# A change to a kernel

A Trainium2 kernel in Tile. Each change is traced through the code before it is run; then its result is given, and at the end why.

## The inputs

From the reference program:

~~~python
D_MODEL = 1024
BATCH = 1
SEQ = 512
DEPTH = 2
GRID_W = 64
CTX_LEN = 256
N_EVEN = (DEPTH + 1) // 2
N_ODD = DEPTH // 2
D_FF = 2816
N_MOD = 9
EPS = 1e-6
NEG_INF = -1e30
GM_CHUNK = 128
GM_GROUPS = 4
GM_WIDTH = D_MODEL // 2
GM_GROUP_CH = GM_WIDTH // GM_GROUPS
HEAD_DIM = 64
N_Q_HEADS = (D_MODEL // 2) // HEAD_DIM
N_KV_HEADS = 2
Q_PER_KV = N_Q_HEADS // N_KV_HEADS
WINDOW = 128
ATT_BLOCK = 128
ROPE_BASE = 10000.0
Q_WIDTH = N_Q_HEADS * HEAD_DIM
KV_WIDTH = N_KV_HEADS * HEAD_DIM
KV_START = 2 * GM_WIDTH + Q_WIDTH
EVEN_IN = KV_START + 2 * KV_WIDTH
EVEN_MIX = GM_WIDTH + Q_WIDTH
RNN_WIDTH = D_MODEL
RG_HEADS = 4
RG_BLOCK = RNN_WIDTH // RG_HEADS
CONV_W = 4
CONV_LEFT = 1
RG_C = 8.0
ODD_IN = 2 * RNN_WIDTH
kernel_name = "hybrid_gmlp_swa_rglru_prefix_dit"
_drawn_inputs = setup_inputs
def setup_inputs(seed: int = 0) -> dict:
    key = jax.random.key(seed)
    ks = jax.random.split(key, 32)
    f32 = jnp.float32
    n = lambda k, s, sc: jax.random.normal(k, s, f32) * sc
    a_init = jax.random.uniform(ks[25], (N_ODD, 2, RNN_WIDTH), f32, 0.9, 0.999)
    return {
        "x": n(ks[0], (BATCH, SEQ, D_MODEL), 1.0),
        "c": n(ks[1], (BATCH, D_MODEL), 1.0),
        "ctx": n(ks[2], (BATCH, CTX_LEN, D_MODEL), 1.0),
        "c_ctx": n(ks[3], (D_MODEL,), 1.0),
        "ada_w": n(ks[4], (DEPTH, D_MODEL, N_MOD * D_MODEL), 0.5 * D_MODEL ** -0.5),
        "ada_b": n(ks[5], (DEPTH, N_MOD * D_MODEL), 0.02),
        "norm_g": 1.0 + n(ks[6], (DEPTH, 3, D_MODEL), 0.02),
        "ffn_w_gate": n(ks[7], (DEPTH, 2, D_MODEL, D_FF), D_MODEL ** -0.5),
        "ffn_w_up": n(ks[8], (DEPTH, 2, D_MODEL, D_FF), D_MODEL ** -0.5),
        "ffn_w_down": n(ks[9], (DEPTH, 2, D_FF, D_MODEL), D_FF ** -0.5),
        "ev_w_in": n(ks[10], (N_EVEN, D_MODEL, EVEN_IN), D_MODEL ** -0.5),
        "ev_w_out": n(ks[11], (N_EVEN, EVEN_MIX, D_MODEL), EVEN_MIX ** -0.5),
        "gm_norm_g": 1.0 + n(ks[12], (N_EVEN, GM_WIDTH), 0.02),
        "gm_ws": n(ks[13], (N_EVEN, GM_GROUPS, GM_CHUNK, GM_CHUNK), GM_CHUNK ** -0.5),
        "gm_bs": 1.0 + n(ks[14], (N_EVEN, GM_GROUPS, GM_CHUNK), 0.02),
        "attn_sink": n(ks[15], (N_EVEN, N_Q_HEADS), 1.0),
        "od_w_in": n(ks[16], (N_ODD, D_MODEL, ODD_IN), D_MODEL ** -0.5),
        "od_w_out": n(ks[17], (N_ODD, RNN_WIDTH, D_MODEL), RNN_WIDTH ** -0.5),
        "conv_w": n(ks[18], (N_ODD, CONV_W, RNN_WIDTH), CONV_W ** -0.5),
        "conv_b": n(ks[19], (N_ODD, RNN_WIDTH), 0.02),
        "rg_wa": n(ks[20], (N_ODD, 2, RG_HEADS, RG_BLOCK, RG_BLOCK), RG_BLOCK ** -0.5),
        "rg_ba": n(ks[21], (N_ODD, 2, RNN_WIDTH), 0.02),
        "rg_wx": n(ks[22], (N_ODD, 2, RG_HEADS, RG_BLOCK, RG_BLOCK), RG_BLOCK ** -0.5),
        "rg_bx": n(ks[23], (N_ODD, 2, RNN_WIDTH), 0.02),
        "rg_lambda": jnp.log(a_init) - jnp.log1p(-a_init),
        "final_norm_g": 1.0 + n(ks[24], (D_MODEL,), 0.02),
    }
def setup_inputs(seed=0):
    import zlib
    import numpy as np
    out = dict(_drawn_inputs(seed))
    spreads = {}
    factors = {'norm_g': 4.906,
     'gm_norm_g': 25.884,
     'gm_bs': 28.88,
     'attn_sink': 8.0,
     'conv_b': 9.182,
     'rg_ba': 46.929,
     'rg_bx': 33.872,
     'final_norm_g': 8.032}
    for name, (base, spread) in spreads.items():
        noise = np.random.default_rng([zlib.crc32(name.encode()), seed]).standard_normal(out[name].shape)
        drawn = base * np.exp(spread * noise) if base else spread * noise
        out[name] = __import__('jax').numpy.asarray(drawn.astype(out[name].dtype))
    for name, factor in factors.items():
        out[name] = (out[name] * factor).astype(out[name].dtype)
    return out
~~~

## The kernel

This version passes the check below. Parts that the changes do not touch are left out, as marked.

~~~python
import heapq
import itertools
import math
from contextlib import ExitStack
import numpy as np
import concourse.bass as bass
import concourse.tile as tile
from concourse import mybir
from concourse._compat import with_exitstack
F32 = mybir.dt.float32
F32R = mybir.dt.float32r
BF16 = mybir.dt.bfloat16
# ... lines 13 to 15 left out
PSUM = bass.MemoryType.PSUM
# ... lines 17 to 20 left out
NCTX = 256
NX = 512
NT = NCTX + NX
# ... lines 24 to 26 left out
TA, TB = (0, 384), (384, 768)
# ... lines 28 to 59 left out
class Clock:
# ... lines 61 to 63 left out
        self.seq = itertools.count()
    def at(self, dt, fn):
        heapq.heappush(self.heap, (self.t + dt, next(self.seq), fn))
    def tick(self):
        while self.heap and self.heap[0][0] <= self.t:
            heapq.heappop(self.heap)[2]()
@with_exitstack
def hybrid_kernel(ctx: ExitStack, tc: tile.TileContext, a: dict, out: bass.AP):
    nc = tc.nc
    pe, act, dve, pool, sp = nc.tensor, nc.scalar, nc.vector, nc.gpsimd, nc.sync
    clk = Clock()
    const = ctx.enter_context(tc.tile_pool(name="const", bufs=1))
    xp = ctx.enter_context(tc.tile_pool(name="xp", bufs=2))
    hp = ctx.enter_context(tc.tile_pool(name="hp", bufs=1))
# ... lines 78 to 86 stand in the diff
    def mm(o, w, x, start, stop, passes=1, again=False):
        pe.matmul(o, w, x, start=start, stop=stop, skip_group_check=again)
        n = 1
        for s in x.shape[1:]:
            n *= s
        clk.t += max(n, 230) / 2.4 + 13.5 if passes == 1 else passes * max(n, 128) / 2.4 + 2.5
    def mm3(o, w, x, start, stop, again=False):
        mm(o, w[0], x[0], start, False, again=again)
        mm(o, w[0], x[1], False, False, again=again)
        mm(o, w[1], x[0], False, stop, again=again)
        clk.tick()
    def split(hi, lo, src, src_hi=None):
        act.activation(hi, src if src_hi is None else src_hi, AF.Copy)
        dve.tensor_tensor(lo, src, hi.bitcast(F32), op=ALU.subtract)
# ... lines 101 to 103 left out
    def rsqrt(v, y, n, scale, where, e=pool):
        s = const.tile([128, 12], F32, tag="rs_" + where, name="rs_" + where)
        m, q = s[:, 0:n], s[:, 4:4 + n]
        dve.tensor_scalar(m, v, scale, EPS, op0=ALU.mult, op1=ALU.add)
        dve.tensor_scalar(q.bitcast(U32), m.bitcast(U32), 1, None, op0=ALU.logical_shift_right)
        dve.tensor_scalar(y.bitcast(U32), q.bitcast(U32), -1.0, float(0x5F3759DF), op0=ALU.mult, op1=ALU.add)
        for _ in range(3):
# ... lines 111 to 118 left out
    def gelu2(dst, x, n):
        t = temp("gelu")[:, 0:n]
        act.activation(t, x, AF.Square)
        dve.scalar_tensor_tensor(t, t, 1.0 / 0.044715, x, op0=ALU.add, op1=ALU.mult)
        act.activation(t, t, AF.Tanh, scale=0.044715 * math.sqrt(2.0 / math.pi))
        dve.scalar_tensor_tensor(dst, t, 1.0, x, op0=ALU.add, op1=ALU.mult)
    order = []
    def slot(name="w"):
        return wp.tile([128, 1024], F32R, tag="w", name=name)
    class Chunk:
# ... lines 129 to 134 left out
        def load(self):
            self.raw = rp.tile([128, 2048], F32, tag="raw", name="raw")
            view = self.raw[:, :self.nk * self.nc].rearrange("p (k c) -> p k c", k=self.nk)
            for dst, src in self.parts:
                sp.dma_start(out=dst(view), in_=src)
        def prep(self):
            n = self.nk * self.nc // 512
            tiles = []
            for i in range(n + 1):
                if i < n:
                    stream["used"] += 1
                    tiles.append(slot())
                    act.activation(tiles[i][:, 0:512], self.raw[:, i * 512:i * 512 + 512], AF.Copy)
                if i > 0:
                    t = tiles[i - 1]
                    dve.tensor_tensor(t[:, 512:1024], self.raw[:, i * 512 - 512:i * 512], t[:, 0:512].bitcast(F32), op=ALU.subtract)
                    self.made[i - 1] = t
                self.wants = i + 1 < n
                if i < n:
                    yield
        def w(self, k, c0, c1):
            p, o = divmod(k * self.nc, 512)
            return self.made[p][:, o + c0:o + c1], self.made[p][:, 512 + o + c0:512 + o + c1]
    class Seven(Chunk):
        step = SEVEN_STEP
        def prep(self):
            v = self.raw.rearrange("p (k c) -> p k c", k=8)
            a11, a21, a12, a22 = v[:, 0:4, 0:128], v[:, 0:4, 128:256], v[:, 4:8, 0:128], v[:, 4:8, 128:256]
            s3 = temp("s3").rearrange("p (k c) -> p k c", k=4)
            src = {7: s3, 1: a11, 6: a11, 5: a21, 2: a12, 4: a22, 3: a12}
            def halves_of(key):
                return [self.made_[key][:, o:o + 512].rearrange("p (k c) -> p k c", k=4) for o in (0, 512)]
            def low(key):
                h, l = halves_of(key)
                dve.tensor_tensor(l, src[key], h.bitcast(F32), op=ALU.subtract)
# ... lines 170 to 176 stand in the diff
                    dve.tensor_tensor(s3, a11, a21, op=ALU.add)
                elif key == 6:
                    dve.tensor_tensor(a21, a21, a22, op=ALU.add)
                    low(before)
                    before = None
                    dve.tensor_tensor(a11, a21, a11, op=ALU.add)
                elif key == 3:
                    dve.tensor_tensor(a12, a11, a12, op=ALU.add)
                act.activation(halves_of(key)[0], src[key], AF.Copy)
                if before is not None:
                    low(before)
                before = key
                self.wants = key != 3
                yield
# ... lines 191 to 196 left out
    def step():
# ... lines 198 to 204 left out
        if next(stream["job"], "over") == "over":
# ... lines 206 to 209 left out
    def beat():
        stream["beating"] = step()
        if stream["beating"]:
            clk.at(order[min(stream["prepped"], len(order) - 1)].step, beat)
    def pump():
        load_ahead()
        if not stream["beating"]:
            stream["beating"] = True
            clk.at(0.0, beat)
# ... lines 219 to 222 left out
    def need(c, key=None):
        load_ahead()
        while (order.index(c) >= stream["prepped"]) if key is None else (key not in c.made):
            assert step(), f"a chunk is used before it is there {stream} {order.index(c)}"
    def cols(src, c0, n):
        return [(lambda v: v, src[:, c0:c0 + n].rearrange("(k p) c -> p k c", p=128))]
    ffn_plan = {}
    for l in range(2):
        for j in range(2):
# ... lines 232 to 246 left out
            if l == 0:
# ... lines 248 to 250 left out
                for i in range(2):
                    cq.append(Chunk(8, 256, [
                        ((lambda v, q=q: v[:, :, q * 64:(q + 1) * 64]),
                         w[:, 1024 + h * 64:1024 + h * 64 + 64].rearrange("(k p) c -> p k c", p=128))
                        for q, h in enumerate((2 * i, 4 + 2 * i, 2 * i + 1, 5 + 2 * i))
# ... lines 256 to 288 left out
    sp.dma_start(out=ident, in_=a["k_ident"])
    rows = []
    def row_load(name, *parts):
        t = temp(name)
        r = 0
        for src, l, n in parts:
            ap = a[src] if l is None else a[src][l:l + 1]
# ... lines 296 to 300 left out
    def columns(*which):
        for i in which:
            t, n, v = rows[i]
            ps = bank()
# ... lines 305 to 307 left out
    ada_stack = ctx.enter_context(ExitStack())
    adap = ada_stack.enter_context(tc.tile_pool(name="adap", bufs=2))
    start = ExitStack()
    sap = start.enter_context(tc.tile_pool(name="start", bufs=4))
    first_w = []
    first_left = [(cc, m) for cc in range(4) for m in (1, 0)]
    def first_load():
        if first_left:
            cc, m = first_left.pop(0)
            w = sap.tile([128, 8, 256], F32, tag="w", name="fw")
            for k in range(0, 8, 4):
                sp.dma_start(out=w[:, k:k + 4], in_=a["ada_w"][0, k * 128:k * 128 + 512, m * 1024 + cc * 256:m * 1024 + cc * 256 + 256]
# ... lines 320 to 324 left out
    stage = []
    def stage_load(i):
        stage.append(wp.tile([128, 1024], F32, tag="w", name="stage"))
        src = a["ctx"][0] if i < 2 else a["x"][0, NCTX * (i // 2 - 1):]
        sp.dma_start(out=stage[i], in_=src[i % 2 * 128:i % 2 * 128 + 128])
    for i in range(3):
        stage_load(i)
    first_load()
    first_load()
    for i in range(3, 6):
        stage_load(i)
    first_load()
    first_load()
# ... lines 338 to 351 stand in the diff
    ada_load(0)
    ada_load(1)
    quarters = adap.tile([128, 128], F32, name="quarters", bufs=1)
    dve.tensor_reduce(quarters[:, 0:32], ident.rearrange("p (q c) -> p c q", q=4), axis=mybir.AxisListType.X, op=ALU.add)
    dve.tensor_copy(quarters[:, 32:128].rearrange("p (q c) -> p q c", q=3), quarters[:, 0:32].unsqueeze(1).to_broadcast([128, 3, 32]))
    columns(0)
    cs = adap.tile([128, 8, 32], F32, name="cs", bufs=1)
    dve.memset(cs, 0.0)
    for v in range(2):
        act.activation(cs[:, :, v], rows[0][2][:, 8 * v:8 * v + 8], AF.Silu)
    row_load("a", ("ada_b", 0, 72), ("norm_g", None, 48))
    row_load("c", ("rg_ba", None, 16), ("rg_bx", None, 16), ("rg_lambda", None, 16))
    row_load("b", ("ada_b", 1, 72), ("conv_w", None, 32), ("conv_b", None, 8))
# ... lines 365 to 371 left out
    mods_done = {}
    def with_bias(l, m, kt, src, v0=0, v1=2):
        dve.tensor_tensor(
            mods[l][:, m, kt:kt + 2, v0:v1], src,
            adab[l][:, m * 8 + kt:m * 8 + kt + 2].unsqueeze(2).to_broadcast([128, 2, v1 - v0]), op=ALU.add)
        mods_done[l, m] = mods_done.get((l, m), 0) + 1
    def ada_jobs():
        late = []
        def finish(l, m, nv, red):
            ps = bank()
            mm(ps[:, 0:32 * nv], quarters, red.rearrange("p c v j -> p (c v j)"), True, True, 4)
            src = ps[:, 0:32 * nv].rearrange("p (c v t q) -> p c t v q", c=4, v=nv, t=2)
            for q in range(4):
                r = slice(32 * q, 32 * q + 32)
                dve.tensor_tensor(
                    mods[l][r, m].rearrange("p (c t) v -> p c t v", t=2)[:, :, :, 0:nv], src[r, :, :, :, q],
                    adab[l][r, m * 8:m * 8 + 8].rearrange("p (c t) -> p c t", t=2).unsqueeze(3).to_broadcast([32, 4, 2, nv]), op=ALU.add)
            mods_done[l, m] = 4
        for i, ((l, m, cc), h) in enumerate(ada_halves):
            ada_load(i + 1)
# ... lines 392 to 423 stand in the diff
    def ada_event():
# ... lines 425 to 431 stand in the diff
        return mods[l][:, m]
    H = ([hp.tile([128, NT], F32R, name=f"hhi{k}") for k in range(DK)],
         [hp.tile([128, NT], F32R, name=f"hlo{k}") for k in range(DK)])
    kept = {}
    def saved(l, j):
        if (l, j) not in kept:
            kept[l, j] = dp.tile([128, 8, NT], F32, name=f"kept{l}{j}")
        return kept[l, j]
    class Norm:
        def __init__(self, l, j, c0, c1):
            self.l, self.j, self.c0, self.c1 = l, j, c0, c1
            self.n = c1 - c0
            self.which = f"{c0 // 384}"
# ... lines 445 to 448 left out
        def add(self, k):
            x = X[k // 4][:, k % 4, self.c0:self.c1]
            if self.j != 1 and (self.l, self.j // 2) in SEVEN:
                clk.at(1500.0, lambda: sp.dma_start(out=saved(self.l, self.j // 2)[:, k, self.c0:self.c1], in_=x))
            if k == 0:
                self.ssq = (const.tile([128, 384], F32, tag="ssq", name="ssq") if self.c1 < NT else temp("ssq"))[:, :self.n]
                act.activation(self.ssq, x, AF.Square)
            else:
                t = temp("sq")[:, :self.n]
# ... lines 458 to 464 left out
        def stats(self):
            nt = self.n // 128
            ps = bank()
            for i in range(nt):
                mm(ps[:, i:i + 1], self.ssq[:, i * 128:(i + 1) * 128], ones[:, 0:1], True, True, 4)
# ... lines 470 to 478 left out
        def spread(self):
            self.rb = bank()
            for i in range(self.n // 128):
                mm(self.rb[:, i * 128:(i + 1) * 128], self.r[:, i:i + 1].to_broadcast([128, 128]), ident, True, True, 4)
        def apply(self, k):
            h = self.h[k] = temp("h")[:, :self.n]
            for s, e, v in segs(self.c0, self.c1):
                o = slice(s - self.c0, e - self.c0)
                dve.scalar_tensor_tensor(h[:, o], X[k // 4][:, k % 4, s:e], self.A[:, k, v:v + 1], self.rb[:, o], op0=ALU.mult, op1=ALU.mult)
                act.activation(H[0][k][:, s:e], h[:, o], AF.Identity, bias=self.B[:, k, v:v + 1])
        def halve(self, k):
            h = self.h.pop(k)
            for s, e, v in segs(self.c0, self.c1):
                o = slice(s - self.c0, e - self.c0)
                dve.scalar_tensor_tensor(H[1][k][:, s:e], h[:, o], self.B[:, k, v:v + 1], H[0][k][:, s:e].bitcast(F32),
                                         op0=ALU.add, op1=ALU.subtract)
            self.left -= 1
            if not self.left and self.c1 == NT:
                bg["on"] = not bg["hold"]
        def run(self, after=2500.0):
            self.left = DK
            self.flush()
            clk.at(after, self._stats)
        def _stats(self):
            self.stats()
            self.prep_mod()
            clk.at(3600.0, self._spread)
        def _spread(self):
            self.spread()
            for k in range(DK):
                clk.at(200.0 + 1100.0 * k, lambda k=k: self.apply(k))
                clk.at(1250.0 + 1100.0 * k, lambda k=k: self.halve(k))
    def ready(c1, norms):
        for nrm in norms:
            while nrm.c0 < c1 and nrm.left:
                clk.t = max(clk.t, clk.heap[0][0])
                clk.tick()
# ... lines 516 to 519 left out
    def update(d, c0, c1, ps, g):
        for s, e, v in segs(c0, c1):
            x = X[d // 4][:, d % 4, s:e]
            dve.scalar_tensor_tensor(x, ps[:, s - c0:e - c0], g[:, d, v:v + 1], x, op0=ALU.mult, op1=ALU.add)
    def ffn(l, j, halves, before, nxt, reserve=(), pre={}):
        hi, lo = H
# ... lines 526 to 529 left out
        after = []
        with tc.tile_pool(name=f"ffn{l}{j}", bufs=4) as fp:
            def gate_up(p, spans, G):
# ... lines 533 to 535 left out
                for c0, c1 in spans:
# ... lines 537 to 540 left out
                    for f in (p, p + 1):
                        o = (f - p) * 128
                        made = (c0, f, 0) in pre
                        pg, pu = (pre[c0, f, i] if made else bank("pgu") for i in range(2))
                        for ps, w in ((pg, wg), (pu, wu)):
                            for k in range(0 if made else DK):
                                mm3(ps[:, 0:n], w.w(k, o, o + 128), (hi[k][:, c0:c1], lo[k][:, c0:c1]), k == 0, k == DK - 1)
                            if ps is pg:
                                s = temp("silu")[:, 0:n]
                                act.activation(s, pg[:, 0:n], AF.Silu)
                        g = temp("g")[:, 0:n]
                        dve.tensor_tensor(g, pu[:, 0:n], s, op=ALU.mult)
                        split(G[f][0][:, c0:c1], G[f][1][:, c0:c1], g)
            def down(f0, ng, G, w, c, d, c0, c1):
                if state["gate"] is None:
                    state["gate"] = gates(l, 2 + 6 * j, 0.5)
                ps = bank("pd")
                for f in range(ng):
                    mm3(ps[:, 0:c1 - c0], w.w(f, d * 128, d * 128 + 128),
                        (G[f0 + f][0][:, c0:c1], G[f0 + f][1][:, c0:c1]), f == 0, f == ng - 1)
                if saving and f0 < 18:
                    v = 1 if c1 <= NCTX else 0
                    t = temp("add")[:, 0:c1 - c0]
                    act.activation(t, ps[:, 0:c1 - c0], AF.Copy, scale=state["gate"][:, 4 * c + d, v:v + 1])
                    pool.dma_start(out=saved(l, j)[:, 4 * c + d, c0:c1], in_=t, accum_op=ALU.add)
                else:
                    update(4 * c + d, c0, c1, ps, state["gate"])
            L, R = slice(0, 384), slice(384, 768)
            saving = (l, j) in SEVEN
            F, forms = {}, []
            def whole(t, k, c):
                dve.tensor_tensor(t, hi[k][:, c].bitcast(F32), lo[k][:, c].bitcast(F32), op=ALU.add)
            def form(k):
# ... lines 574 to 577 left out
                p, q, r = (temp("form")[:, 0:384] for _ in range(3))
                whole(p, k, L)
                whole(q, k, R)
                whole(r, k + 4, R)
                dve.tensor_tensor(p, p, q, op=ALU.subtract)
                dve.tensor_tensor(q, q, r, op=ALU.subtract)
# ... lines 584 to 587 left out
            def last_form(k):
                p, q = (temp("form")[:, 0:384] for _ in range(2))
                whole(p, k + 4, L)
                dve.tensor_tensor(q, F[2][0][:, k].bitcast(F32), F[2][1][:, k].bitcast(F32), op=ALU.add)
                dve.tensor_tensor(p, p, q, op=ALU.subtract)
                split(hi[k][:, R], lo[k][:, R], p)
            def plan_forms(fn, apart):
# ... lines 595 to 598 left out
                        forms.remove(job)
                        job()
                for i, job in enumerate(jobs):
                    clk.at(apart * i, lambda job=job: run(job))
            def flush_forms():
                while forms:
                    forms.pop(0)()
            def operand(key, k):
                if key in (1, 2, 3):
                    kk, c = {1: (k, L), 2: (k + 4, L), 3: (k + 4, R)}[key]
                elif key == 4:
                    kk, c = k, R
                else:
# ... lines 612 to 621 stand in the diff
                    if key == 5 and "last" not in F:
                        F["last"] = True
# ... lines 624 to 652 stand in the diff
                    dve.tensor_tensor(t, src, t, op=ALU.mult)
                    split(G[p + f][0][:, c], G[p + f][1][:, c], t)
                seven(gu[p][0], gate)
                seven(gu[p][1], up)
            spans = [(0, NCTX), (NCTX, NT)] if saving else wide
            if saving:
                F3 = fp.tile([128, 8, 384], F32R, name="form3", bufs=1)
            for gi, (f0, ng, dn) in enumerate(steps):
                G = {f: (fp.tile([128, NT], F32R, tag="ghi", name="ghi"), fp.tile([128, NT], F32R, tag="glo", name="glo"))
                     for f in range(f0, f0 + ng)}
# ... lines 663 to 668 stand in the diff
                        done(*gu[p])
                    for c in range(2):
                        need(dn[c])
                        for d in range(4):
                            for c0, c1 in spans:
                                down(f0, ng, G, dn[c], c, d, c0, c1)
                        done(dn[c])
                    continue
# ... lines 677 to 682 stand in the diff
                        for d in range(8):
                            sp.dma_start(out=X[d // 4][:, d % 4, c0:c1], in_=saved(l, j)[:, d, c0:c1])
                else:
                    for p in (f0, f0 + 2):
                        gate_up(p, wide, G)
                        done(*gu[p])
                bg["on"] = False
                stream.update(reserve)
                for c0, c1 in halves:
                    end = c1 == c_hi
                    nrm = nxt(c0, c1)
                    after.append(nrm)
                    for c in range(2):
# ... lines 696 to 703 left out
    def project_out(chunks, halves, gate, nxt):
        after = [nxt(*h) for h in halves]
        for ti, i in ((0, 0), (0, 1), (1, 0), (0, 2), (0, 3), (1, 1), (1, 2), (1, 3)):
# ... lines 707 to 709 left out
            for d in range(2):
                ps = bank("po")
                for k in range(DK):
                    mm3(ps[:, 0:c1 - c0], ch.w(k, d * 128, d * 128 + 128),
                        (H[0][k][:, c0:c1], H[1][k][:, c0:c1]), k == 0, k == DK - 1)
                update(2 * i + d, c0, c1, ps, gate)
# ... lines 716 to 721 left out
    def even_mixer(before):
        hi, lo = H
        xd = dp.tile([128, 8, NT], F32, name="xd")
        with ExitStack() as es:
            ep = es.enter_context(tc.tile_pool(name="even", bufs=1))
            trp = es.enter_context(tc.tile_pool(name="even_tr", bufs=1))
            def tr(tag, bufs):
                return trp.tile([128, 512], F32R, tag=tag, name=tag, bufs=bufs)
            sinkb = ep.tile([128, 8], F32, name="sinkb")
            sp.dma_start(out=sinkb, in_=a["attn_sink"][0].partition_broadcast(128))
            sink8 = ep.tile([128, 8], F32, name="sink8")
            dve.tensor_scalar(sink8, sinkb, 1.0 / SCALE, None, op0=ALU.mult)
            pm = temp("pm")
            sp.dma_start(out=pm[:, 0:128], in_=a["k_perm"])
            sp.dma_start(out=pm[:, 128:384], in_=a["k_masks"].rearrange("p m n -> p (m n)"))
            perm = ep.tile([128, 128], F32R, name="perm")
            act.copy(perm, pm[:, 0:128])
            masks = ep.tile([128, 2, 128], BF16, name="masks")
            act.copy(masks.rearrange("p m n -> p (m n)"), pm[:, 128:384])
            identb = ep.tile([128, 128], BF16, name="identb")
            act.copy(identb, ident)
            gm = ep.tile([128, 4], F32, name="gm")
            sp.dma_start(out=gm, in_=a["gm_norm_g"][0].rearrange("(g p) -> p g", p=128))
            bsB = ep.tile([128, 512], F32, name="bsB")
            sp.dma_start(out=bsB, in_=a["gm_bs"][0].rearrange("g p -> (g p)").partition_broadcast(128))
# ... lines 747 to 749 left out
            wsr = temp("wsr")
            sp.dma_start(out=wsr.rearrange("p (g q) -> p g q", g=4), in_=a["gm_ws"][0].rearrange("g p q -> p g q"))
            for i in range(2):
                sp.dma_start(out=xd[:, 4 * i:4 * i + 4, :], in_=X[i])
            q_tiles = [ep.tile([128, 2, NT], F32, name=f"q{i}") for i in range(2)]
            KV = rp.tile([128, 2, NT], F32, tag="raw", name="kvraw")
            def Q(i):
                return q_tiles[i // 2][:, i % 2]
            def project_in(i, c0, c1):
                ch = (ckv, cq[0], cq[1])[i // 2]
                need(ch)
                ps = bank()
                for k in range(DK):
                    w = ch.w(k, (i % 2) * 128, (i % 2) * 128 + 128)
                    mm3(ps[:, 0:c1 - c0], w, (hi[k][:, c0:c1], lo[k][:, c0:c1]), k == 0, k == DK - 1)
                act.copy(KV[:, i, c0:c1] if i < 2 else Q(i - 2)[:, c0:c1], ps[:, 0:c1 - c0])
            def rope(src):
                s_hi, s_lo = tr("sh", 2), tr("sl", 2)
                split(s_hi, s_lo, src)
                ps = bank()
                mm(ps, perm, s_hi, True, False)
                mm(ps, perm, s_lo, False, True)
                t2 = temp()
                dve.tensor_tensor(t2, ps, rope_s, op=ALU.mult)
                dve.tensor_tensor(src, src, rope_c, op=ALU.mult)
                dve.tensor_tensor(src, src, t2, op=ALU.add)
# ... lines 776 to 778 left out
            def values(t0, t1):
                c = slice(t0 * 128, t1 * 128)
                ps = bank()
# ... lines 782 to 784 left out
            def fill_u(i, c0, c1):
# ... lines 786 to 791 left out
                ps = bank()
                for k in range(DK):
                    mm3(ps[:, 0:384], ch.w(k, o, o + 128), (hi[k][:, c0:c1], lo[k][:, c0:c1]), k == 0, k == DK - 1)
# ... lines 795 to 798 left out
            def fill_z(t):
# ... lines 800 to 802 left out
                ps = bank()
                for i in range(2):
                    for k in range(DK):
                        o = ps[:, i * 256:i * 256 + 256]
                        whi, wlo = cz[i].w(k, 0, 256)
                        mm(o, hi[k][:, c], whi, k == 0, False)
                        mm(o, hi[k][:, c], wlo, False, False)
                        mm(o, lo[k][:, c], whi, False, k == DK - 1)
                        clk.tick()
                z, zn = temp("z"), temp("zn")
                gelu2(z, ps, 512)
                st = ep.tile([128, 2], F32, tag="zst", name="zst", bufs=2)
# ... lines 815 to 822 left out
            def fill_s(t):
                zh, zl = Z.pop(t)
                U = gated["u"]
                c = slice(t * 128, t * 128 + 128)
                ps = bank()
                for g in range(4):
                    s = slice(g * 128, (g + 1) * 128)
                    mm3(ps[:, s], (zh[:, s], zl[:, s]), (ws_hi[:, s], ws_lo[:, s]), True, True)
                t1 = temp("gz")
# ... lines 832 to 843 left out
            class Unit:
# ... lines 845 to 848 left out
                def weigh(self):
# ... lines 850 to 855 left out
                    st = self.st = ep.tile([128, 2, 12], F32, tag="ast", name="ast", bufs=4)
                    def scores(o, i, c0, c1, stop):
                        s = slice(i * 128, i * 128 + 128)
                        mm(o, qh[r, s], kv[r, 0, c0:c1], True, False)
                        mm(o, ql[r, s], kv[r, 0, c0:c1], False, False)
                        mm(o, qh[r, s], kv[r, 1, c0:c1], False, stop)
                    self.kblocks = [0, 1]
                    S = {}
                    if kind == "x":
# ... lines 865 to 867 left out
                        for hh in range(2):
                            ps = bank("sl")
                            scores(ps[:, 0:n], 2 * p + hh, NCTX + k0 * 128, NCTX + k1 * 128, False)
                            edge = [(0, 0)] * (j > 0) + [(n - 128, 1)] * (j < 3)
                            for e, (o, m) in enumerate(edge):
                                mm(ps[:, o:o + 128], identb, masks[:, m], False, e == len(edge) - 1)
                            S[hh] = ps
                            dve.tensor_reduce(st[:, hh, 1:2], ps[:, 0:n], axis=mybir.AxisListType.X, op=ALU.max)
                    pc = bank("sc")
                    for hh in range(2):
                        scores(pc[:, hh * 256:hh * 256 + 256], 2 * p + hh, 0, NCTX, True)
                    dve.tensor_reduce(st[:, :, 0:1], pc.rearrange("p (h n) -> p h n", h=2), axis=mybir.AxisListType.X, op=ALU.max)
# ... lines 880 to 886 left out
                    Pc = temp("pc")
                    for hh in range(2):
                        b = st[:, hh, 2:3]
                        act.activation(Pc[:, hh * 256:hh * 256 + 256], pc[:, hh * 256:hh * 256 + 256], AF.Exp,
                                       bias=b, scale=SCALE, accum_out=st[:, hh, 4:5])
                        if kind == "x":
                            P[hh] = temp("pl")
                            act.activation(P[hh][:, 0:n], S[hh][:, 0:n], AF.Exp, bias=b, scale=SCALE, accum_out=st[:, hh, 5:6])
                    for hh in range(2):
                        act.activation(st[:, hh, 6:7], sinkb[:, h0 + hh:h0 + hh + 1], AF.Exp, bias=st[:, hh, 2:3])
                    self.src = [[Pc[:, hh * 256 + b * 128:hh * 256 + b * 128 + 128] for b in range(2)]
                                + ([P[hh][:, b * 128:b * 128 + 128] for b in range(k1 - k0)] if kind == "x" else [])
                                for hh in range(2)]
                def turn(self, store):
                    self.store = store
                    nb = len(self.kblocks)
                    for b in range(0, nb, 2):
                        ps = bank("pt")
                        m = min(2, nb - b)
                        for bb in range(m):
                            for hh in range(2):
                                o = (bb * 2 + hh) * 128
                                pe.transpose(ps[:, o:o + 128], self.src[hh][b + bb], ident)
                                clk.t += 107
                        split(store[b // 2][0][:, 0:m * 256], store[b // 2][1][:, 0:m * 256], ps[:, 0:m * 256])
                    del self.src
                    st = self.st
                    dve.tensor_reduce(st[:, :, 7:8], st[:, :, 4:7], axis=mybir.AxisListType.X, op=ALU.add)
                    dve.reciprocal(st[:, :, 8:9], st[:, :, 7:8])
                def gather(self):
                    r, st = self.r, self.st
                    ps = bank("pv")
                    nb = len(self.kblocks)
                    for b, kb in enumerate(self.kblocks):
                        s, v = slice((b % 2) * 256, (b % 2) * 256 + 256), slice(kb * 128, kb * 128 + 128)
                        ph, pl = self.store[b // 2]
                        mm3(ps[:, 0:256], (kv[:, 2, v], kv[:, 3, v]), (ph[:, s], pl[:, s]), b == 0, b == nb - 1)
                    for hh in range(2):
                        mm(ps[:, 256 + hh * 128:384 + hh * 128], st[:, hh, 8:9].to_broadcast([128, 128]), ident, True, True, 4)
                    w = temp("w")
                    act.copy(w[r, 0:256], ps[r, 256:512])
# ... lines 928 to 936 left out
            rope_c, rope_s = temp("rope_c"), temp("rope_s")
            sp.dma_start(out=rope_c, in_=a["k_cos"])
            sp.dma_start(out=rope_s, in_=a["k_sin"])
# ... lines 940 to 942 left out
            def store_of(kind):
                if kind == "c":
                    return next(narrow)
                if not stores:
# ... lines 947 to 949 left out
                    wide = [slot("pw") for _ in range(3)]
                    raw = rp.tile([128, 2048], F32R, tag="raw", name="praw")
# ... lines 952 to 957 left out
            def fill_in(i):
# ... lines 959 to 968 left out
                elif i == 2:
                    values(3, 6)
                elif i > 2:
                    rope(Q(i - 3)[:, NCTX:])
            def gating_weights():
                ps = bank()
# ... lines 975 to 979 left out
            late = ([lambda i=i, t=t: fill_u(i, *t) for i in range(4) for t in (TA, TB)]
                    + [lambda t=t: fill_z(t) for t in range(6)])
            for n, f in enumerate(late):
                i = FILL0 + n * FILLN // len(late)
# ... lines 984 to 990 left out
            for i, u in enumerate(units):
# ... lines 992 to 996 left out
                for f in fills.pop(i, ()):
# ... lines 998 to 1007 left out
            for c0, c1 in (TA, TB):
                for k in range(DK):
                    split(hi[k][:, c0:c1], lo[k][:, c0:c1], (U[:, k] if k < 4 else Q(k - 4))[:, c0:c1])
            stream.update(limit=SLOTS, ahead=2)
            pump()
            for i in range(2):
                X[i] = xp.tile([128, 4, NT], F32, tag="x", name=f"x{i}")
                sp.dma_start(out=X[i], in_=xd[:, 4 * i:4 * i + 4, :])
    def odd_mixer(before):
        hi, lo = H
        xd = dp.tile([128, 8, NX], F32, name="xd1")
        for i in range(2):
            sp.dma_start(out=xd[:, 4 * i:4 * i + 4, :], in_=X[i][:, :, NCTX:])
        with tc.tile_pool(name="odd", bufs=1) as op:
            sc = op.tile([128, 2, 16], F32, name="sc")
            spp, spn = sc[:, 0], sc[:, 1]
            scr = temp("scr")
# ... lines 1025 to 1027 left out
            act.activation(z, ab, AF.Exp, scale=-1.0)
# ... lines 1029 to 1049 left out
            def xx_mm(k, c0, c1):
# ... lines 1051 to 1054 left out
                ps = xps[k, c0] = bank()
                for kk in range(DK):
                    mm3(ps[:, 0:384], ch.w(kk, o, o + 128), (hi[kk][:, c0:c1], lo[kk][:, c0:c1]), kk == 0, kk == DK - 1)
                if k % 2 and c0:
                    done(ch)
            def conv(k):
                xr = op.tile([128, 774], F32, tag="xr", name="xr", bufs=2)
                for c in (slice(0, 1), slice(257, 260), slice(772, 774)):
                    pool.memset(xr[:, c], 0.0)
                ps = xps.pop((k, 0))
                act.copy(xr[:, 1:257], ps[:, 0:256])
                act.copy(xr[:, 260:388], ps[:, 256:384])
                act.copy(xr[:, 388:772], xps.pop((k, 384))[:, 0:384])
                y = XC[k] = area["xc"][:, k % 4]
                for o, n, d in ((0, 256, 0), (259, 512, 256)):
                    act.activation(y[:, d:d + n], xr[:, o:o + n], AF.Identity, bias=convb[:, k:k + 1], scale=convw[:, k:k + 1])
# ... lines 1071 to 1085 left out
            def do_rg(k):
# ... lines 1087 to 1094 left out
                for q, dst, b in ((0, r, rgba), (1, i, rgbx)):
                    for d in range(2):
                        for c0, c1 in (TA, TB):
                            ps = bank()
                            for kk in range(2):
                                mm3(ps[:, 0:384], ch.w(4 * d + 2 * q + kk, jt * 128, jt * 128 + 128),
# ... lines 1101 to 1105 left out
                for d in range(2):
                    act.activation(m[d], r[d], AF.Tanh, scale=spp[:, d * 8 + k:d * 8 + k + 1])
                for d in range(2):
                    act.activation(hs[d], r[d], AF.Exp, scale=spn[:, d * 8 + k:d * 8 + k + 1])
# ... lines 1110 to 1119 left out
                cc, cx = slice(NCTX - 1, None, -1), slice(NT - 1, NCTX - 1, -1)
                dve.tensor_tensor_scan(m[1][:, cc], hs[1][:, cc], b[1][:, cc], 0.0, op0=ALU.mult, op1=ALU.add)
# ... lines 1122 to 1125 left out
            def do_gx(k):
# ... lines 1127 to 1129 left out
                ps = bank()
                for kk in range(DK):
                    mm3(ps, ch.w(kk, o, o + 128), (hi[kk][:, NCTX:], lo[kk][:, NCTX:]), kk == 0, kk == DK - 1)
                if k % 2:
                    done(ch)
                v = temp("gx") if k in made else S[k]
# ... lines 1136 to 1154 left out
            for c0, c1 in (XA, XB):
                for k in range(DK):
                    split(hi[k][:, c0:c1], lo[k][:, c0:c1], S[k][:, c0 - NCTX:c1 - NCTX])
            for i in range(2):
                X[i] = xp.tile([128, 4, NT], F32, tag="x", name=f"x{i}")
                sp.dma_start(out=X[i][:, :, NCTX:], in_=xd[:, 4 * i:4 * i + 4, :])
# ... lines 1161 to 1165 left out
    pre = {(0, f, i): None for f in range(2) for i in range(2)}
    def first_ada(cc, between=lambda: None):
        pss = {}
        for m in (1, 0):
            w = first_w.pop(0)
            ps = pss[m] = bank()
            for k in range(DK):
                mm(ps[0:32, 0:256], cs[:, k, :], w[:, k, :], k == 0, k == DK - 1, 4)
            first_load()
        between()
        ks = slice(2 * cc, 2 * cc + 2)
        for m in (1, 0):
            mt = temp("mt").rearrange("p (t r) -> p t r", r=32)
# ... lines 1179 to 1181 left out
            with_bias(0, m, 2 * cc, mt[:, 0:2, 0:2])
        dve.scalar_tensor_tensor(A0[:, ks], mods[0][:, 1, ks], 1.0, normg[:, ks].unsqueeze(2).to_broadcast([128, 2, 2]),
                                 op0=ALU.add, op1=ALU.mult)
    X = [xp.tile([128, 4, NT], F32, tag="x", name=f"x{i}") for i in range(2)]
# ... lines 1186 to 1188 left out
    def arrive(c0, c1):
        for i in range(c0 // 128, c1 // 128):
            src = stage[i]
            for h in range(2):
                ps = bank()
                for k in range(4):
                    pe.transpose(ps[:, k * 128:(k + 1) * 128], src[:, (4 * h + k) * 128:(4 * h + k + 1) * 128], ident)
                dve.tensor_copy(X[h][:, :, i * 128:(i + 1) * 128], ps.rearrange("p (k t) -> p k t", k=4))
            act.activation(src, src, AF.Square, accum_out=ssq0[:, i:i + 1])
# ... lines 1198 to 1206 left out
        for k in ks:
            nrm.halve(k)
    def save_first(c0, c1):
        for i in range(2):
            sp.dma_start(out=saved(0, 0)[:, 4 * i:4 * i + 4, c0:c1], in_=X[i][:, :, c0:c1])
    one = arrive(*TA)
    first_ada(0, lambda: columns(1))
    one.spread()
    need(order[1])
    for cc in range(4):
        ks = (2 * cc, 2 * cc + 1)
        first_norm(one, *ks)
        if cc < 3:
            first_ada(cc + 1)
        if cc == 0:
            two = arrive(*TB)
            for key in pre:
                pre[key] = bank("pre")
        for k in ks:
            for (c, f, i), ps in pre.items():
                mm3(ps[:, 0:384], (wg, wu)[i].w(k, f * 128, f * 128 + 128),
                    (H[0][k][:, 0:384], H[1][k][:, 0:384]), k == 0, k == DK - 1)
        if cc == 1:
            save_first(*TA)
            columns(2, 3)
            two.spread()
            first_norm(two, 0, 1, 2)
        if cc == 2:
            save_first(*TB)
            first_norm(two, 3, 4, 5)
        for _ in range(6):
            ada_step()
    first_norm(two, 6, 7)
    start.close()
    stream["limit"] = SLOTS
# ... lines 1242 to 1251 stand in the diff
        ada_step()
    ada_stack.close()
    odd_mixer(norms)
    halves = (XA, XB)
    norms = project_out(cwo1, halves, gates(1, 5, 0.5), norm_of(1, 2))
    fin = {}
    class Final:
        def __init__(self, c0, c1):
            self.c0, self.n = c0, (c1 - c0) // 128
            if not fin:
                fin["g"] = wp.tile([128, 1024], F32, tag="w", name="fg")
                sp.dma_start(out=fin["g"][:, 0:1024], in_=a["final_norm_g"].partition_broadcast(128))
            self.st = const.tile([128, self.n, 4], F32, tag="fst", name="fst", bufs=2)
            self.o = {}
        def add(self, k):
            if k == 3:
                clk.at(600.0, lambda: self.turn(0))
        def turn(self, h):
            for i in range(self.n):
                t = self.c0 + i * 128
                ps = bank("pf")
                for k in range(4):
                    pe.transpose(ps[:, k * 128:(k + 1) * 128], X[h][:, k, t:t + 128], ident)
                o = self.o[h, i] = temp("o")
                act.activation(o, ps, AF.Square, accum_out=self.st[:, i, h:h + 1])
                dve.tensor_tensor(o, ps, fin["g"][:, h * 512:(h + 1) * 512], op=ALU.mult)
        def run(self):
            clk.at(600.0, self.emit)
        def emit(self):
            self.turn(1)
            st, n = self.st, self.n
            dve.tensor_tensor(st[:, :, 2], st[:, :, 0], st[:, :, 1], op=ALU.add)
            r = const.tile([128, n], F32, tag="fr", name="fr", bufs=2)
            rsqrt(st[:, :, 2], r, n, 1.0 / D, "f", dve)
            for i in range(n):
                for h in range(2):
                    o = self.o[h, i]
                    if h:
                        dve.tensor_scalar(o, o, r[:, i:i + 1], None, op0=ALU.mult)
                    else:
                        act.activation(o, o, AF.Copy, scale=r[:, i:i + 1])
                    t = self.c0 + i * 128 - NCTX
                    sp.dma_start(out=out[0, t:t + 128, h * 512:(h + 1) * 512], in_=o)
    ffn(1, 1, halves, norms, Final)
    while clk.heap:
        clk.t = clk.heap[0][0]
        clk.tick()
_INS = ["x", "c", "ctx", "c_ctx", "ada_w", "ada_b", "norm_g", "ffn_w_gate", "ffn_w_up", "ffn_w_down", "ev_w_in",
# ... lines 1300 to 1316 left out
~~~

## The check

Each version is built for the chip and then run in the instruction-level simulator with its race detector on. The run must end, and the outputs must be finite and agree with the reference within bounds. A version can fail by a data race, a semaphore race, a deadlock, NaN or inf, wrong values, a read of memory that it has not written, or a refusal by the build. The simulator fills memory that was never written with NaN and refuses most reads of bytes that still belong to an earlier tile. Tile gives a tile its slot at its first write; tiles of one tag take their slots in the order in which the code first writes them, while other ready work may be reordered; a deadlock over slots is found when the kernel is built.

## Change 1, to the kernel above

~~~diff
--- before.py
+++ after.py
@@ -78,9 +78,16 @@
     wp = ctx.enter_context(tc.tile_pool(name="wp", bufs=SLOTS))
     rp = ctx.enter_context(tc.tile_pool(name="rp", bufs=2))
     tp = ctx.enter_context(tc.tile_pool(name="tp", bufs=8))
-    psp = ctx.enter_context(tc.tile_pool(name="psp", bufs=8, space=PSUM))
+    psp = ctx.enter_context(tc.tile_pool(name="psp", bufs=6, space=PSUM))
+    psx = ctx.enter_context(tc.tile_pool(name="psx", bufs=2, space=PSUM))
     dp = ctx.enter_context(tc.tile_pool(name="dp", bufs=1, space=DRAM))
+    banks = {"n": 0, "six": False}
     def bank(name="ps"):
+        banks["n"] = (banks["n"] + 1) % 8
+        if banks["n"] >= 6 and banks["six"]:
+            banks["n"] = 0
+        if banks["n"] >= 6:
+            return psx.tile([128, 512], F32, tag="px", name=name)
         return psp.tile([128, 512], F32, tag="ps", name=name)
     def temp(name="t"):
         return tp.tile([128, 512], F32, tag="t", name=name)
@@ -170,7 +177,7 @@
                 self.made[key] = (h, l)
             self.made_ = {}
             before = None
-            for key in (7, 1, 6, 5, 2, 4, 3):
+            for key in (1, 7, 6, 2, 5, 4, 3):
                 stream["used"] += 1
                 self.made_[key] = slot()
                 if key == 7:
@@ -338,14 +345,14 @@
     stream.update(limit=0, ahead=2, used=6)
     pump()
     stream["ahead"] = 0
-    ada_halves = [(j, h) for j in [(0, m, cc) for m in (2, 4, 3, 5, 7, 6, 8) for cc in range(4)]
-                  + [(1, m, cc) for m in (1, 0, 2, 4, 3, 5, 7, 6, 8) for cc in range(4)] for h in range(2)]
+    ada_halves = [(j, h) for j in [(0, m, cc) for m in (2, 4, 3, 5, 7, 6, 8) for cc in range(2)]
+                  + [(1, m, cc) for m in (1, 0, 2, 4, 3, 5, 7, 6, 8) for cc in range(2)] for h in range(4)]
     ada_tiles, ada_seen = {}, set()
     def ada_load(i):
         if i < len(ada_halves) and i not in ada_seen:
             (l, m, cc), h = ada_halves[i]
-            w = adap.tile([128, 4, 256], F32, tag="aw", name="aw")
-            sp.dma_start(out=w, in_=a["ada_w"][l, h * 512:h * 512 + 512, m * 1024 + cc * 256:m * 1024 + cc * 256 + 256]
+            w = adap.tile([128, 2, 512], F32, tag="aw", name="aw")
+            sp.dma_start(out=w, in_=a["ada_w"][l, h * 256:h * 256 + 256, m * 1024 + cc * 512:m * 1024 + cc * 512 + 512]
                          .rearrange("(k p) c -> p k c", p=128))
             ada_tiles[i] = w
             ada_seen.add(i)
@@ -392,32 +399,32 @@
             w = ada_tiles.pop(i)
             nv = 1 if l == 1 and m >= 5 else 2
             if h == 0:
-                acc = adap.tile([128, 2, 256], F32, tag="acc", name="acc")
-            for k in range(4):
+                acc = adap.tile([128, 2, 512], F32, tag="acc", name="acc", bufs=1)
+            for k in range(2):
                 for v in range(nv):
-                    s = cs[:, h * 4 + k, v:v + 1]
+                    s = cs[:, h * 2 + k, v:v + 1]
                     if h == 0 and k == 0:
                         dve.tensor_scalar(acc[:, v, :], w[:, k, :], s, None, op0=ALU.mult)
                     else:
                         dve.scalar_tensor_tensor(acc[:, v, :], w[:, k, :], s, acc[:, v, :], op0=ALU.mult, op1=ALU.add)
                     yield
-                if k == 3 and late:
-                    late.pop(0)()
-            if h == 1:
+            if late:
+                late.pop(0)()
+            if h == 3:
                 if cc == 0:
                     red = adap.tile([128, 4, nv, 8], F32, tag=f"red{nv}", name="red", bufs=1)
-                t = adap.tile([128, 512], F32, tag="acc", name="acc_t")[:, 0:nv * 256]
-                dve.transpose(t, acc[:, 0:nv].rearrange("p v c -> p (v c)"))
-                yield
-                dve.tensor_reduce(red[:, cc], t.rearrange("p (v j r) -> p v j r", v=nv, r=32), axis=mybir.AxisListType.X, op=ALU.add)
-                yield
-                if cc == 3:
+                for v in range(nv):
+                    t = temp("acc_t")
+                    dve.transpose(t, acc[:, v])
+                    dve.tensor_reduce(red[:, 2 * cc:2 * cc + 2, v], t.rearrange("p (c j r) -> p c j r", c=2, r=32), axis=mybir.AxisListType.X, op=ALU.add)
+                    yield
+                if cc == 1:
                     late.append(lambda l=l, m=m, nv=nv, red=red: finish(l, m, nv, red))
         for _ in range(3):
             yield
         late.pop(0)()
     ada = ada_jobs()
-    bg = {"on": True, "hold": False, "over": False}
+    bg = {"on": True, "hold": False, "over": False, "every": 2000.0}
     def ada_step():
         if next(ada, "over") == "over":
             bg["over"] = True
@@ -425,7 +432,7 @@
         if bg["on"]:
             ada_step()
         if not bg["over"]:
-            clk.at(500.0 if mods_done.get((0, 2), 0) < 4 else 800.0, ada_event)
+            clk.at(800.0 if mods_done.get((0, 2), 0) < 4 else bg["every"], ada_event)
     def mod(l, m):
         while mods_done.get((l, m), 0) < 4:
             ada_step()
@@ -612,10 +619,17 @@
                     h, lw = {5: F[1], 6: F[2], 7: (F3[:, 0:4], F3[:, 4:8])}[key]
                     return h[:, k], lw[:, k]
                 return hi[kk][:, c], lo[kk][:, c]
+            held = {}
+            def hold():
+                banks["six"] = True
+                for n in (6, 5):
+                    held[n] = psx.tile([128, 512], F32, tag="px", name="seeded")[:, 0:384]
+                    mm(held[n], hi[0][:, 0:128], hi[0][:, L], True, True)
             def seven(ch, emit):
-                ps = {n: bank("pgu")[:, 0:384] for n in (7, 1, 6, 5)}
-                u, v, w = (temp("uvw")[:, 0:384] for _ in range(3))
-                for key, to in ((7, 7), (1, 1), (6, 6), (5, 5), (2, 1), (4, 7), (3, 5)):
+                ps = {n: bank("pgu")[:, 0:384] for n in (1, 7)}
+                ps.update(held)
+                u, v = (temp("uv")[:, 0:384] for _ in range(2))
+                for key, to in ((1, 1), (7, 7), (6, 6), (2, 1), (5, 5), (4, 6), (3, 5)):
                     need(ch, key)
                     if key not in (1, 2, 3):
                         flush_forms()
@@ -624,29 +638,30 @@
                         plan_forms(last_form, 2000.0)
                     h, lw = ch.made[key]
                     for k in range(4):
-                        mm3(ps[to], (h[:, k], lw[:, k]), operand(key, k), k == 0 and key == to, k == 3, again=key != to)
+                        w, x = (h[:, k], lw[:, k]), operand(key, k)
+                        mm3(ps[to], w, x, k == 0 and key in (1, 7), k == 3, again=key not in (1, 7))
                     stream["used"] -= 1
                     pump()
                     if key == 1:
-                        act.copy(u, ps[1])
+                        act.activation(ps[6], ps[1], AF.Copy, scale=-1.0)
                     elif key == 6:
-                        dve.tensor_tensor(u, ps[6], u, op=ALU.subtract)
-                        dve.tensor_tensor(v, ps[7], u, op=ALU.add)
-                    elif key == 5:
-                        dve.tensor_tensor(v, v, ps[5], op=ALU.subtract)
-                        emit(1, R, v)
+                        act.activation(ps[5], ps[6], AF.Copy, scale=-1.0)
+                    elif key == 7:
+                        act.copy(u, ps[7])
                     elif key == 2:
                         emit(0, L, ps[1])
+                    elif key == 5:
+                        dve.tensor_tensor(v, u, ps[5], op=ALU.subtract)
+                        emit(1, R, v)
                     elif key == 4:
-                        dve.tensor_tensor(w, ps[7], u, op=ALU.add)
-                        emit(1, L, w)
+                        dve.tensor_tensor(u, u, ps[6], op=ALU.add)
+                        emit(1, L, u)
                     elif key == 3:
-                        dve.tensor_tensor(u, ps[5], u, op=ALU.subtract)
-                        emit(0, R, u)
+                        emit(0, R, ps[5])
             def gate_up_seven(p, G):
                 s = {}
                 def gate(f, c, src):
-                    t = s[f, c.start] = temp("silu")[:, 0:384] if (f, c) == (0, L) else src
+                    t = s[f, c.start] = src if f else temp("silu")[:, 0:384]
                     act.activation(t, src, AF.Silu)
                 def up(f, c, src):
                     t = s[f, c.start]
@@ -663,6 +678,8 @@
                 if gi < len(steps) - 1:
                     for p in range(f0, f0 + ng, 2):
                         if saving and p:
+                            if not held:
+                                hold()
                             gate_up_seven(p, G)
                             continue
                         gate_up(p, halves if p == 0 else wide, G)
@@ -677,6 +694,7 @@
                 if saving:
                     gate_up_seven(f0, G)
                     gate_up_seven(f0 + 2, G)
+                    banks.update(six=False, n=5)
                     for i in range(2):
                         X[i] = xp.tile([128, 4, NT], F32, tag="x", name=f"x{i}")
                     for c0, c1 in halves:
@@ -1242,10 +1260,10 @@
     clk.at(0.0, ada_event)
     halves = (TA, TB)
     norms = ffn(0, 0, halves, [], norm_of(0, 1), {"ahead": 1}, pre)
-    bg.update(on=True, hold=True)
+    bg.update(on=True, hold=True, every=6000.0)
     even_mixer(norms)
     norms = project_out(cwo0, halves, gates(0, 5, 1.0), norm_of(0, 2))
-    bg["hold"] = False
+    bg.update(hold=False, every=2500.0)
     norms = ffn(0, 1, halves, norms, norm_of(1, 0))
     norms = ffn(1, 0, halves, norms, norm_of(1, 1))
     while not bg["over"]:
~~~

### Trace

1. The diff, hunk by hunk.
 - Pools: the 8-bank `psp` becomes `psp` (6 banks, tag `ps`) plus `psx` (2 banks, tag `px`). `bank()` rotates a counter `n`, and `n` of 6 or 7 goes to `psx`.
 - `Seven.prep`: key order becomes 1,7,6,2,5,4,3.
 - Ada loads: `[128,4,256]` becomes `[128,2,512]`, with 2 column blocks and 4 row parts.
 - `ada_jobs`: `acc` is `[128,2,512]` with one buffer; the transpose goes to a `temp`.
 - `ada_event`: new intervals.
 - `hold`/`seven`: products 6 and 5 accumulate in two held `px` banks that ScalarE seeds.
 - `gate`: a temp for both f=0 outputs.
 - Calls to `hold`, the reset of `six`, and `every` updates.

2. Algebra of `seven`. The old outputs are P1+P2; P7+P6-P1-P5; P7+P4+P6-P1; P5+P3-(P6-P1). New: key 1 writes ps6=-P1, key 6 adds to give P6-P1, and ps5=-(P6-P1). Key 5 gives ps5=P5-(P6-P1), and `v = u - ps5` with u=P7 is the old (1,R). Key 4 adds into ps6 and u+ps6 is the old (1,L). Key 3 into ps5 is the old (0,R). All four agree.

3. Do the seeds survive the first matmul without start? The Trainium skill's PSUM page says ScalarE writes leave the written bits alone, and that a matmul without `first_mm` adds where the bit is set. `mm(held[n], hi[0][:, 0:128], hi[0][:, L], True, True)` sets the bits of columns 0 to 383 on 128 partitions. No later start touches these banks while `six` steers `bank()` to `psp`. The fp32 ScalarE write to PSUM is legal. Seeds are added to as intended.

4. `prep` under the new order. Key 1 copies a11. Key 7 writes s3 and afterwards runs low(1), with a11 still intact. Key 6 changes a21, runs low(7) on s3, then changes a11. Key 2 runs low(6); key 5 runs low(2) on the unmodified a12; key 4 runs low(5); key 3 changes a12 and then runs low(4). Each low reads its proper source, and the consumer's order matches the slot order.

5. Forms. Key 7 is not in (1,2,3), so `flush_forms()` precedes it; `last_form` is planned at 5 and flushed at 4, which is the only key reading `hi[k][:, R]` for k<4. Key 2 reads k+4, L, which no form writes. `gate` with f=1 works in place in u or v (SBUF), and with f=0 in a temp, so `up` has one PSUM input. The temps made for one gate and up pair fall from seven to six.

6. Ada jobs. A part is 256 rows, k of 2, with `cs[:, h * 2 + k]` covering 0..7 over h=0..3. `acc` per partition is 4096 B once, against 2048 B twice. `red[:, 2*cc:2*cc+2, v]` is [128,2,8], and t as (c=2, j=8, r=32) reduces to the same. `late` gets one entry per m and is popped in the next part, or by the closing pop. Consistent.

7. Split pools. Formerly any free bank of eight served a request. Now a request with n in {6,7} can only use two banks. Which long-lived tiles land there? `pre` holds four banks from the k=0 matmuls of the cc=0 trip until `gate_up` in `ffn(0, 0, ...)` reads them.

8. Count of printed `bank()` calls; the first returns n=1, so call i has n = i mod 8. `columns(0)`: 1. `arrive(*TA)`: 3 tiles by 2 halves, 2–7. `first_ada(0)`: 8, 9, with `columns(1)` 10. `one.spread()`: 11. `first_ada(1)`: 12, 13. `arrive(*TB)`: 14–19. `pre`: 20–23, n = 4, 5, 6, 7. So two of the four `pre` tiles own both `px` slots, taken at their k=0 matmul in the cc=0 trip.

9. Calls after that: cc=1 makes `first_ada(2)` 24, 25 (n=0,1), `columns(2, 3)` 26, 27 (n=2,3), `two.spread()` 28 (n=4). cc=2 makes `first_ada(3)` 29 (n=5) and 30 (n=6). Call 30 is the m=0 result for channel tiles 6 and 7, and it needs a `px` slot. `six` is still False, so nothing reroutes it.

10. Could reordering free a `px` slot first? A `pre` tile is read by `act.activation(s, pg[:, 0:n], AF.Silu)` or the multiply by `pu`, after its accumulation through k=7. k=6 and 7 need `H[0][k]`, written by `first_norm(one, 6, 7)`, whose bias for these tiles comes from `with_bias(0, m, 2 * cc, ...)` with cc=3, m=0. That reads the bank of call 30. Call 30 therefore waits for `pre`, and `pre` waits for call 30. The cycle is in data and slots, so no schedule opens it.

11. Left-out lines (365–371, 1179–1181, 1186–1188, 1198–1206) might add calls. One extra before `pre` puts it on n=5,6,7,0 and `first_ada(3)` on 6,7; two extra put it on 6,7,0,1, with `two.spread()` on 6 and `first_ada(3)` on 7 first. Both still block, since tiles of one tag are first written in code order. Three or more extra would shift `pre` off one or both `px` banks and open the cycle. The `ada_step` calls add none so early: six per trip, while the first `finish` needs eight parts of four yields or more.

12. Old code at this place: four `pre`, and four remaining banks shared by all, so call 30 found a slot.

13. Remaining place: in the saving ffn, after its last `gate_up_seven`, `banks.update(six=False, n=5)` sends the next call to `px`, where it waits for the last read of a held tile, already issued. That closes.

14. Weighing: arithmetic, seeding, weight order and ada reshaping hold. The fault met first is the slot cycle between `pre` and the `first_ada(3)` bank, certain if the hidden lines add at most two calls. The build is expected to report a deadlock over PSUM slots.

Verdict before the run: it deadlocks (chance of passing: 30 in 100).

### Result

The version deadlocked.

~~~text
DeadlockException: Deadlock detected!
Tile ps_581 (needed by I-582, InstMatmult from kernel.py::95) is waiting for a slot of tag 'px' of pool 'psx' (bufs=2); all of that tag's slots are held by pre_406, pre_407.
Tile w_948 (needed by I-949, InstActivation from kernel.py::192) is waiting for a slot of tag 'w' (without tag= or offset=, a tile's tag is its name) of pool 'wp' (bufs=12); all of that tag's slots are held by w_273, w_275, w_278, w_281, w_285, w_287, w_290, w_293, w_412, w_426, w_496, w_513.
Tile raw_1005 (needed by I-1006, InstDMACopy from kernel.py::146) is waiting for a slot of tag 'raw' (without tag= or offset=, a tile's tag is its name) of pool 'rp' (bufs=2); all of that tag's slots are held by raw_335, raw_337.
Tile acc_694 (needed by I-695, InstTensorScalarPtr from kernel.py::407) is waiting for a slot of tag 'acc' (without tag= or offset=, a tile's tag is its name) of pool 'adap' (bufs=1); all of that tag's slots are held by acc_439.
Tile pgu_852 (needed by I-902, InstMatmult from kernel.py::95) is waiting for a slot of tag 'ps' of pool 'psp' (bufs=6); all of that tag's slots are held by pgu_737, pgu_851, pre_404, pre_405, ps_269, ps_534.
Tile aw_699 (needed by I-700, InstDMACopy from kernel.py::355) is waiting for a slot of tag 'aw' (without tag= or offset=, a tile's tag is its name) of pool 'adap' (bufs=2); all of that tag's slots are held by aw_641, aw_692.
If the tiles on a line above must be live at the same time, raise bufs= for their tag or give some of them another tag.
  line 1331, in kernel: with tile.TileContext(nc) as tc:
~~~

## Trying a fix

Step 10 found this fault, on the count of steps 8 and 9: `ps_581` is call 30, and `pre_406` and `pre_407` hold both `px` slots of `psx`. The repair must let any free bank serve any request, so the split itself goes.

~~~diff
--- before.py
+++ after.py
@@ -79,14 +79,7 @@
     rp = ctx.enter_context(tc.tile_pool(name="rp", bufs=2))
     tp = ctx.enter_context(tc.tile_pool(name="tp", bufs=8))
-    psp = ctx.enter_context(tc.tile_pool(name="psp", bufs=6, space=PSUM))
-    psx = ctx.enter_context(tc.tile_pool(name="psx", bufs=2, space=PSUM))
+    psp = ctx.enter_context(tc.tile_pool(name="psp", bufs=8, space=PSUM))
     dp = ctx.enter_context(tc.tile_pool(name="dp", bufs=1, space=DRAM))
-    banks = {"n": 0, "six": False}
     def bank(name="ps"):
-        banks["n"] = (banks["n"] + 1) % 8
-        if banks["n"] >= 6 and banks["six"]:
-            banks["n"] = 0
-        if banks["n"] >= 6:
-            return psx.tile([128, 512], F32, tag="px", name=name)
         return psp.tile([128, 512], F32, tag="ps", name=name)
     def temp(name="t"):
@@ -622,7 +615,6 @@
             held = {}
             def hold():
-                banks["six"] = True
                 for n in (6, 5):
-                    held[n] = psx.tile([128, 512], F32, tag="px", name="seeded")[:, 0:384]
+                    held[n] = bank("seeded")[:, 0:384]
                     mm(held[n], hi[0][:, 0:128], hi[0][:, L], True, True)
             def seven(ch, emit):
@@ -695,5 +687,4 @@
                     gate_up_seven(f0, G)
                     gate_up_seven(f0 + 2, G)
-                    banks.update(six=False, n=5)
                     for i in range(2):
                         X[i] = xp.tile([128, 4, NT], F32, tag="x", name=f"x{i}")
~~~

With eight shared slots, four `pre` tiles, two `rb` tiles and the pair of `first_ada(3)` just fit. The two seeded tiles keep their own banks until their last use, so no later start clears their bits, and six remain for the rest. The other waiting tiles in the message look like followers of this cycle. What remains is a hidden second fault, perhaps over tag `t`, which `acc_t` now shares. Chance of passing: 80 in 100.

The patched version passed the check.

The run confirms that one tag of eight slots ends the deadlock, and tag `t` raised none; the patched version was not run on a chip. The patch cures the fault and gives up the split into `psp` and `psx`; seeding, weight order and ada parts stay. "The repair must let any free bank serve any request" is too strong: a split that keeps this call off the slots of `pre` breaks the cycle. That `ps_581` is call 30 is only likely, resting on left-out lines.

## Why change 1 failed

A tile gets its slot at its first write, as the section on the check says, and each waiting line of the message names one tag of one pool for it; so slots of another tag cannot help a request, however many are free. A tile that must be produced before any slot of a full tag can be released therefore may not wait for that tag. In the kernel before the change these tiles shared eight slots of one tag, so four were left beside `pre`.

On a chip. The build stops while the instructions are being ordered, so no program exists and nothing reaches a chip.

The trace in hindsight. The verdict was right, and steps 8 to 10 decided it: two `pre` tiles own `px`, and a later prologue bank needs one. The message confirms the holders; for the waiter it prints a tile name and line 95, the matmul inside `mm`, which many calls share, so its identity as call 30 stays likely.

Step 8 counts printed calls only, and step 11 says so; two `pre` tiles in each pool fit n = 4, 5, 6, 7. Step 11 is false in "Three or more extra would shift `pre` off one or both `px` banks and open the cycle": the count repeats every eight calls, so eight extra put `pre` back on 4 to 7. With three extra, `pre` on 7, 0, 1, 2 takes only one `px` slot, as the step says.

The patched version has no rotating count, so where a call falls no longer matters there.

To carry over. When one pool of interchangeable slots is split, count which part each long-lived tile lands in. Where such tiles hold every slot of a part, check that no later tile sent to that part must be produced before any of them can be released.
